# A change to a kernel

A Trainium2 kernel in Tile for eight cores. Each change is traced through the code before it is run; then its result is given, and at the end why.

## The inputs

From the reference program:

~~~python
D_MODEL = 2048
BATCH = 1
SEQ = 512
DEPTH = 1
POOL_WIDTH = D_MODEL // 2
POOL_WINDOWS = (2, 4, 8, 16)
POOL_GROUPS = len(POOL_WINDOWS)
POOL_GROUP_DIM = POOL_WIDTH // POOL_GROUPS
SB_HEAD_DIM = 128
SB_HEADS = (D_MODEL // 2) // SB_HEAD_DIM
SB_WIDTH = SB_HEADS * SB_HEAD_DIM
N_BRANCHES = 2
IN_WIDTH = POOL_WIDTH + 3 * SB_WIDTH + N_BRANCHES * D_MODEL
D_FF = 4 * D_MODEL
Q_BLOCK = 128
N_MOD = 6
EPS = 1e-6
kernel_name = "hybrid_pool_stickbreak_gated_block"
_drawn_inputs = setup_float32
def setup_float32(seed: int = 0) -> dict:
    key = jax.random.key(0)
    ks = jax.random.split(key, 20)
    f32 = jnp.float32
    L = DEPTH
    def nrm(k, shape, fan_in, gain=1.0):
        return jax.random.normal(k, shape, f32) * (gain * fan_in ** -0.5)
    return {
        "x": jax.random.normal(ks[0], (BATCH, SEQ, D_MODEL), f32),
        "c": jax.random.normal(ks[1], (BATCH, D_MODEL), f32),
        "w_ada": nrm(ks[2], (L, D_MODEL, N_MOD * D_MODEL), D_MODEL, 0.5),
        "b_ada": 0.02 * jax.random.normal(ks[3], (L, N_MOD * D_MODEL), f32),
        "norm1_w": 1.0 + 0.05 * jax.random.normal(ks[4], (L, D_MODEL), f32),
        "w_in": nrm(ks[5], (L, D_MODEL, IN_WIDTH), D_MODEL),
        "q_norm_w": 1.0 + 0.05 * jax.random.normal(ks[6], (L, SB_HEAD_DIM), f32),
        "k_norm_w": 1.0 + 0.05 * jax.random.normal(ks[7], (L, SB_HEAD_DIM), f32),
        "w_pool": nrm(ks[8], (L, POOL_GROUPS, POOL_GROUP_DIM, POOL_GROUP_DIM), POOL_GROUP_DIM),
        "pool_scale": 1.0 + 0.1 * jax.random.normal(ks[9], (L, POOL_WIDTH), f32),
        "w_a_up": nrm(ks[10], (L, POOL_WIDTH, D_MODEL), POOL_WIDTH),
        "w_b_up": nrm(ks[11], (L, SB_WIDTH, D_MODEL), SB_WIDTH),
        "w_o": nrm(ks[12], (L, D_MODEL, D_MODEL), D_MODEL),
        "norm2_w": 1.0 + 0.05 * jax.random.normal(ks[13], (L, D_MODEL), f32),
        "w_ff1": nrm(ks[14], (L, D_MODEL, D_FF), D_MODEL),
        "w_ff2": nrm(ks[15], (L, D_FF, D_MODEL), D_FF),
    }
def setup_float32(seed=0):
    import zlib
    import numpy as np
    out = dict(_drawn_inputs(seed))
    spreads = {}
    factors = {'norm1_w': 5.35, 'q_norm_w': 8.0, 'k_norm_w': 8.0, 'pool_scale': 3.803, 'norm2_w': 8.0}
    for name, (base, spread) in spreads.items():
        noise = np.random.default_rng([zlib.crc32(name.encode()), seed]).standard_normal(out[name].shape)
        drawn = base * np.exp(spread * noise) if base else spread * noise
        out[name] = __import__('jax').numpy.asarray(drawn.astype(out[name].dtype))
    for name, factor in factors.items():
        out[name] = (out[name] * factor).astype(out[name].dtype)
    return out
def setup_inputs():
    return {k: jnp.asarray(v).astype(jnp.bfloat16) for k, v in setup_float32(0).items()}
~~~

## The kernel

This version passes the check below.

~~~python
import numpy as np
import concourse.bass as bass
from concourse import mybir
BF = mybir.dt.bfloat16
F32 = mybir.dt.float32
A = mybir.AluOpType
AF = mybir.ActivationFunctionType
ET = mybir.EngineType
GROUPS = [list(range(8))]
CORES = ("core_a", "core_b", "hbm")
EPS = 1e-6
DEPTH = 4
def input_shard_spec():
    return {
        "x": (None, CORES, None),
        "w_ff1": (None, None, CORES),
        "w_ff2": (None, CORES, None),
        "w_a_up": (None, None, CORES),
        "w_b_up": (None, None, CORES),
        "w_o": (None, None, CORES),
        "norm2_w": (None, CORES),
    }
def kernel(tc, ins, outs):
    nc = tc.nc
    out = outs[0]
    x, c, w_ada, b_ada, w_in = (ins[k] for k in ("x", "c", "w_ada", "b_ada", "w_in"))
    table = np.zeros((4, 24), np.float32)
    for g, w in enumerate((2, 4, 8, 16)):
        table[g, :16] = 1.0 / np.minimum(np.arange(16) + 1, w)
        table[g, 16:21] = [1.0 / w, 1.0, g >= 1, g >= 2, g >= 3]
    pool_table = nc.inline_tensor(table, name="pool_table")
    const = tc.sbuf_pool(name="const", bufs=1)
    work = tc.sbuf_pool(name="work", bufs=2)
    wts = tc.sbuf_pool(name="wts", bufs=1)
    psum = tc.psum_pool(name="psum", bufs=8)
    SYNC = mybir.DependencyInfo(mybir.DependencyClass.Sync, mybir.DependencyReason.DATA)
    def collective(dsts, stream, sems=1):
        return tc.collective(replica_groups=GROUPS, shared_outs=dsts, sems=sems, stream=stream)
    def send(cc, i, dst, src, repeat=None, rearrange=None):
        inc = cc.remote_dma_broadcast_einops(dst, src, remote_sem=cc.sems[i], repeat=repeat, rearrange=rearrange)
        cc.wait_inc(cc.sems[i], inc, acquire=[dst])
    def exchange(dst, src, stream, repeat=None, rearrange=None):
        with collective([dst], stream) as cc:
            send(cc, 0, dst, src, repeat, rearrange)
    bulk = []
    def load(dst, src, after=None):
        inst = nc.sync.dma_start(out=dst, in_=src)
        if after is not None:
            tc.add_manual_dep(inst.ins, after.ins.name, SYNC, reason="hold a prefetch back")
        if len(bulk) >= DEPTH:
            tc.add_manual_dep(inst.ins, bulk[-DEPTH].ins.name, SYNC, reason="bound the DMA queue")
        bulk.append(inst)
        return inst
    order = tc.manual_schedule(engines={ET.PE, ET.Activation, ET.DVE, ET.SP})
    with const as cp, work as wk, wts as wp, psum as pp, order:
        def bank(shape=(128, 512), dt=F32, name="mm"):
            return pp.tile(list(shape), dt, name=name, tag="mm")
        c_row = cp.tile([16, 128], BF, name="c_row")
        xs = wk.tile([128, 1024], BF, name="xs", tag="t2", bufs=7)
        nc.scalar.dma_start(out=xs[64:128, :], in_=x[0, :, 1024:2048])
        nc.sync.dma_start(out=xs[0:64, :], in_=x[0, :, 0:1024])
        nc.scalar.dma_start(out=c_row[:], in_=c[0, :].rearrange("(k p) -> k p", p=128))
        sm_a = cp.tile([28, 128], BF, name="sm_a")
        sm_b = cp.tile([12, 128], BF, name="sm_b")
        nc.scalar.preload_act_table_set("sigmoid_and_others")
        pid = nc.sync.partition_id()
        ada_off = pid * 256 + (pid // 4) * 1024
        def load_ada(off, after=None, t=None):
            t = t if t is not None else wp.tile([128, 16, 256], BF, name="ada", tag="w8", bufs=4)
            src = w_ada[0, :, bass.ds(off, 256)].rearrange("(k p) c -> p k c", p=128)
            for s in range(0, 16, 4):
                load(t[:, s : s + 4], src[:, s : s + 4], after)
                after = None
            return t
        ada_a = load_ada(ada_off)
        ident = cp.tile([128, 128], BF, name="ident")
        ones = cp.tile([128, 128], BF, name="ones")
        ones8 = cp.tile([8, 128], F32, name="ones8")
        onesf = cp.tile([128, 128], F32, name="onesf")
        negtri = cp.tile([128, 128], BF, name="negtri")
        comb = cp.tile([128, 64], F32, name="comb")
        comb2 = cp.tile([128, 64], F32, name="comb2")
        zer = cp.tile([128, 128], BF, name="zer")
        eps1 = cp.tile([128, 1], F32, name="eps1")
        one1 = cp.tile([128, 1], F32, name="one1")
        nc.vector.memset(ones[:], 1.0)
        wsrc = wk.tile([128, 512], BF, name="wsrc", tag="t1", bufs=5)
        nc.vector.memset(wsrc[:], 0.0)
        nc.vector.memset(onesf[:], 1.0)
        nc.vector.memset(one1[:], 1.0)
        nc.vector.memset(eps1[:], EPS)
        nc.vector.memset(zer[:], 0.0)
        nc.vector.memset(ones8[:], 1.0)
        nc.gpsimd.affine_select(out=ident[:], in_=ones[:], pattern=[[-1, 128]], compare_op=A.is_equal, fill=0.0, base=0, channel_multiplier=1)
        nc.gpsimd.affine_select(out=comb[:], in_=onesf[:, 0:64], pattern=[[-1, 64]], compare_op=A.is_equal, fill=0.0, base=0, channel_multiplier=1)
        nc.gpsimd.affine_select(out=comb2[:], in_=onesf[:, 0:64], pattern=[[-1, 64]], compare_op=A.is_equal, fill=0.0, base=-64, channel_multiplier=1)
        nc.gpsimd.affine_select(out=negtri[:], in_=zer[:], pattern=[[-1, 128]], compare_op=A.is_gt, fill=-30000.0, base=0, channel_multiplier=1)
        nc.vector.tensor_add(comb[:], comb[:], comb2[:])
        ps_warm = bank(name="ps_warm")
        def warm_pe(n):
            for _ in range(n):
                nc.tensor.matmul(ps_warm[:], lhsT=ones[:], rhs=wsrc[:], start=True, stop=True)
        ps_c = bank((128, 16), BF, name="ps_c")
        nc.tensor.transpose(ps_c[:], c_row[:], ident[0:16, 0:16])
        sig_c = cp.tile([128, 16], F32, name="sig_c")
        nc.scalar.activation(sig_c[:], ps_c[:], AF.Sigmoid)
        cT = cp.tile([128, 16], BF, name="cT")
        nc.vector.tensor_tensor(cT[:], ps_c[:], sig_c[:], A.mult)
        sq_x = wk.tile([128, 1024], BF, name="sq_x", tag="t2", bufs=7)
        ss_x = cp.tile([128, 1], F32, name="ss_x")
        nc.scalar.activation(sq_x[:], xs[:], AF.Square, accum_out=ss_x[:])
        nc.scalar.preload_act_table_set("natural_log_exp_and_others")
        dg = cp.tile([128, 64], F32, name="dg")
        nc.vector.tensor_scalar(dg[:], comb[:], ss_x[:], None, A.mult)
        ps_x = bank((128, 8, 128), BF, name="ps_x")
        for b in range(8):
            nc.tensor.transpose(ps_x[:, b, :], xs[:, b * 128 : b * 128 + 128], ident[:])
        ps_r = bank((128, 64), F32, name="ps_r")
        nc.tensor.matmul(ps_r[:], lhsT=onesf[:], rhs=dg[:], start=True, stop=True)
        warm_pe(4)
        rx = cp.tile([128, 64], F32, name="rx")
        nc.scalar.activation(rx[:], ps_r[:], AF.Ln, bias=eps1[:], scale=1.0 / 2048)
        nc.scalar.activation(rx[:], rx[:], AF.Exp, scale=-0.5)
        nc.scalar.dma_start(out=sm_a[0:16, :], in_=ins["norm1_w"][0, :].rearrange("(k p) -> k p", p=128))
        mine = cp.tile([128, 16, 64], BF, name="mine")
        def make_mine(i):
            h, b = divmod(4 * i, 8)
            return nc.vector.tensor_tensor(
                mine[:, 4 * i : 4 * i + 4, :], ps_x[:, b : b + 4, h * 64 : h * 64 + 64],
                rx[:].unsqueeze(1).broadcast_to([128, 4, 64]), A.mult,
            )
        evx2 = [wp.tile([128, 2, 8, 4, 64], BF, name="evx%d" % i, tag="big8", bufs=5) for i in range(2)]
        evx = [evx2[i // 2][:, i % 2] for i in range(4)]
        evs = [cp.tile([128, 8, 2], F32, name="evs%d" % h) for h in range(2)]
        w_qkvu = wp.tile([128, 16, 4, 128], BF, name="w_qkvu", tag="w16", bufs=4)
        def load_q(k, after=None):
            src = w_in[0, k * 128 : k * 128 + 128, 0:4096].rearrange("p (j n c) -> p j n c", j=4, c=128)
            load(w_qkvu[:, k], src[:, :, bass.ds(pid, 1), :].rearrange("p j n c -> p j (n c)"), after)
        def gemv(wt, name):
            ps = bank((128, 2), F32, name="ps_" + name)
            for b in range(2):
                for k in range(16):
                    nc.tensor.matmul(
                        ps[:, b : b + 1], lhsT=wt[:, k, b * 128 : b * 128 + 128], rhs=cT[:, k : k + 1],
                        start=k == 0, stop=k == 15,
                    )
            return ps
        sTa = cp.tile([128, 28], F32, name="sTa")
        hT = wp.tile([128, 16, 512], BF, name="hT", tag="h16", bufs=1)
        ps4 = [bank(name="ps_p%d" % j) for j in range(4)]
        g1s = []
        def modulate(k):
            h, b = divmod(k, 8)
            src = evx[k // 4][:, :, k % 4, :]
            dst = hT[:, k, :].rearrange("p (r t) -> p r t", r=8)
            sh = evs[h][:, 0:4, :].rearrange("p r b -> p (r b)")
            if k % 2 == 0:
                nc.vector.tensor_scalar(dst, src, g1s[h][:, b : b + 1], sh[:, b : b + 1], A.mult, A.add)
            else:
                nc.scalar.activation(dst, src, AF.Identity, bias=sh[:, b : b + 1], scale=g1s[h][:, b : b + 1])
        def project(k):
            for j in range(4):
                nc.tensor.matmul(ps4[j][:], lhsT=w_qkvu[:, k, j, :], rhs=hT[:, k, :], start=k == 0, stop=k == 15)
        with collective(evx + [t[:] for t in evs], "x", sems=6) as cc:
            def send_x(i):
                send(cc, i, evx[i], mine[:, 4 * i : 4 * i + 4, :], repeat="R p k t -> S p R k t")
            def mod_piece(h, wt):
                ps = gemv(wt, "ada%d" % h)
                m = cp.tile([128, 2], F32, name="m%d" % h)
                inst = nc.vector.tensor_add(m[:], ps[:], sTa[:, 16 + 2 * h : 18 + 2 * h])
                send(cc, 4 + h, evs[h][:], m[:], repeat="R p b -> S p R b")
                g1 = cp.tile([128, 8], F32, name="g1%d" % h)
                nc.vector.scalar_tensor_tensor(
                    g1[:], evs[h][:, 4:8, :].rearrange("p r b -> p (r b)"), 1.0, sTa[:, 8 * h : 8 * h + 8], A.add, A.mult
                )
                g1s.append(g1)
                return inst
            nc.sync.dma_start(out=sm_a[16:18, :], in_=b_ada[0, bass.ds(ada_off, 256)].rearrange("(k p) -> k p", p=128))
            load_q(0)
            load_q(1)
            first = make_mine(0)
            send_x(0)
            make_mine(1)
            send_x(1)
            nc.sync.dma_start(
                out=sm_a[18:20, :], in_=b_ada[0, bass.ds(ada_off + 1024, 256)].rearrange("(k p) -> k p", p=128)
            )
            load_q(2, first)
            load_q(3)
            ps_sa = bank((128, 20), BF, name="ps_sa")
            nc.tensor.transpose(ps_sa[:], sm_a[0:20, :], ident[0:20, 0:20])
            nc.vector.tensor_copy(sTa[:, 0:20], ps_sa[:])
            got = mod_piece(0, ada_a)
            warm_pe(8)
            ada_b = load_ada(ada_off + 1024, got)
            for k in range(4, 8):
                load_q(k)
            for k in range(4):
                modulate(k)
            make_mine(2)
            send_x(2)
            for k in range(4):
                project(k)
            for k in range(4, 8):
                modulate(k)
            make_mine(3)
            send_x(3)
            for k in range(8, 16):
                load_q(k)
            for k in range(4, 6):
                project(k)
            mod_piece(1, ada_b)
            for k in range(6, 8):
                project(k)
            for k in range(8, 16):
                modulate(k)
            for k in range(8, 16):
                project(k)
        ps_u, ps_q, ps_k, ps_v = ps4
        nc.scalar.dma_start(out=sm_b[0:8, :], in_=ins["pool_scale"][0, :].rearrange("(k p) -> k p", p=128))
        nc.scalar.dma_start(out=sm_b[8:9, :], in_=ins["q_norm_w"][:, :])
        nc.scalar.dma_start(out=sm_b[9:10, :], in_=ins["k_norm_w"][:, :])
        nc.scalar.dma_start(out=sm_b[10:12, :], in_=ins["norm2_w"][0, :].rearrange("(k p) -> k p", p=128))
        xraw = wk.tile([128, 16, 64], BF, name="xraw", tag="t2", bufs=7)
        for h in range(2):
            nc.scalar.copy(xraw[:, h * 8 : h * 8 + 8, :], ps_x[:, :, h * 64 : h * 64 + 64])
        xoT = cp.tile([128, 8, 2, 64], BF, name="xoT")
        exchange(xoT[:], xraw[:], "r", rearrange="R p (S b) t -> S p R b t")
        ptab = cp.tile([128, 24], F32, name="ptab")
        nc.sync.dma_start(out=ptab[:], in_=pool_table[bass.ds(pid // 2, 1), :].broadcast_to([128, 24]))
        for j in range(4):
            nc.sync.dma_start(
                out=sm_a[20 + 2 * j : 22 + 2 * j, :],
                in_=b_ada[0, bass.ds(pid * 256 + (2 + j) * 2048, 256)].rearrange("(k p) -> k p", p=128),
            )
        w_gate = wp.tile([128, 16, 2, 256], BF, name="w_gate", tag="w16", bufs=4)
        for j in range(2):
            src = w_in[0, :, bass.ds(pid * 256 + 4096 + j * 2048, 256)].rearrange("(k p) c -> p k c", p=128)
            for k in range(0, 16, 4):
                load(w_gate[:, k : k + 4, j, :], src[:, k : k + 4])
        wpool = wp.tile([128, 4, 2, 256], BF, name="wpool")
        for g in range(0, 4, 2):
            load(wpool[:, g : g + 2], ins["w_pool"][0, g : g + 2].rearrange("g (b p) e -> p g b e", p=128))
        w_up = wp.tile([128, 2, 8, 256], BF, name="w_up", tag="w8", bufs=4)
        for j, nm in enumerate(("w_a_up", "w_b_up")):
            src = ins[nm][0].rearrange("(k p) c -> p k c", p=128)
            for k in range(0, 8, 4):
                load(w_up[:, j, k : k + 4], src[:, k : k + 4])
        ada_rest = {}
        w_gen = wp.tile([128, 2, 16, 256], BF, name="w_gen", tag="w16", bufs=4)
        ada_rest[1] = load_ada(pid * 256 + 3 * 2048, t=w_gen[:, 0])
        ada_rest[0] = load_ada(pid * 256 + 2 * 2048)
        w_o = wp.tile([128, 16, 256], BF, name="w_o", tag="w8", bufs=4)
        src = ins["w_o"][0].rearrange("(k p) c -> p k c", p=128)
        for k in range(0, 16, 4):
            load(w_o[:, k : k + 4], src[:, k : k + 4])
        ada_rest[2] = load_ada(pid * 256 + 4 * 2048)
        w_ff1 = [wp.tile([128, 8, 1024], BF, name="w_ff1", tag="w16", bufs=4) for _ in range(2)]
        src = ins["w_ff1"][0].rearrange("(k p) c -> p k c", p=128)
        for mh in range(2):
            for k in list(range(0, 16, 2)):
                load(
                    w_ff1[k // 8][:, k % 8 : k % 8 + 2, mh * 512 : mh * 512 + 512],
                    src[:, k : k + 2, mh * 512 : mh * 512 + 512],
                )
        ada_rest[3] = load_ada(pid * 256 + 5 * 2048, t=w_gen[:, 1])
        gates = wp.tile([128, 4, 512], F32, name="gates", tag="big8", bufs=5)
        ps_gate = {}
        def gate_mm(j, k0, k1):
            if k0 == 0:
                ps_gate[j] = bank(name="ps_g")
            for kb in range(k0, k1):
                nc.tensor.matmul(
                    ps_gate[j][:], lhsT=w_gate[:, kb, j // 2, (j % 2) * 128 : (j % 2) * 128 + 128], rhs=hT[:, kb, :],
                    start=kb == 0, stop=kb == 15,
                )
        def gate_out(j):
            nc.vector.tensor_copy(gates[:, j, :], ps_gate[j][:])
        ub = [wk.tile([128, 528], F32, name="u%d" % j, tag="t2", bufs=7) for j in range(3)]
        for t in ub:
            nc.gpsimd.memset(t[:, 0:16], 0.0)
        sqs = []
        for ps in (ps_q, ps_k):
            sq = wk.tile([128, 512], BF, name="sq_qk", tag="t1", bufs=5)
            nc.scalar.activation(sq[:], ps[:], AF.Square)
            sqs.append(sq)
        nc.vector.tensor_copy(ub[0][:, 16:528], ps_u[:])
        vT = wk.tile([128, 512], BF, name="vT", tag="t1", bufs=5)
        nc.vector.tensor_copy(vT[:], ps_v[:])
        cur = [ub[0], ub[1]]
        pooled = cp.tile([128, 512], BF, name="pooled")
        def pool_step(j):
            d = 1 << j
            nc.vector.scalar_tensor_tensor(
                cur[1][:, 16:528], cur[0][:, 16 - d : 528 - d], ptab[:, 17 + j : 18 + j], cur[0][:, 16:528],
                A.mult, A.add,
            )
            cur[:] = [cur[1], ub[2] if j % 2 == 0 else ub[1]]
        def pool_end():
            nc.vector.scalar_tensor_tensor(
                pooled[:, 16:512], cur[0][:, 32:528], ptab[:, 16:17], ub[0][:, 32:528], A.mult, A.subtract
            )
            nc.vector.tensor_tensor(cur[0][:, 16:32], cur[0][:, 16:32], ptab[:, 0:16], A.mult)
            nc.vector.tensor_tensor(pooled[:, 0:16], cur[0][:, 16:32], ub[0][:, 16:32], A.subtract)
        pool_step(0)
        pool_step(1)
        gate_mm(0, 0, 5)
        rs = []
        for sq in sqs:
            ps_ss = bank(name="ps_ss")
            nc.tensor.matmul(ps_ss[:], lhsT=ones[:], rhs=sq[:], start=True, stop=True)
            r = wk.tile([128, 512], F32, name="r_qk", tag="t2", bufs=7)
            nc.scalar.activation(r[:], ps_ss[:], AF.Ln, bias=eps1[:], scale=1.0 / 128)
            nc.scalar.activation(r[:], r[:], AF.Exp, scale=-0.5)
            rs.append(r)
        ps_sb = bank((128, 12), BF, name="ps_sb")
        nc.tensor.transpose(ps_sb[:], sm_b[:], ident[0:12, 0:12])
        sTb = cp.tile([128, 12], F32, name="sTb")
        nc.vector.tensor_copy(sTb[:], ps_sb[:])
        ps_sc = bank((128, 28), BF, name="ps_sc")
        nc.tensor.transpose(ps_sc[:], sm_a[:], ident[0:28, 0:28])
        nc.vector.tensor_copy(sTa[:, 20:28], ps_sc[:, 20:28])
        wq = cp.tile([128, 1], F32, name="wq")
        nc.vector.tensor_scalar(wq[:], sTb[:, 8:9], 128.0**-0.5, None, A.mult)
        qn = cp.tile([128, 512], BF, name="qn")
        kn = cp.tile([128, 512], BF, name="kn")
        nc.vector.scalar_tensor_tensor(qn[:], ps_q[:], wq[:], rs[0][:], A.mult, A.mult)
        gate_mm(0, 5, 16)
        pool_step(2)
        nc.vector.scalar_tensor_tensor(kn[:], ps_k[:], sTb[:, 9:10], rs[1][:], A.mult, A.mult)
        pool_step(3)
        gate_out(0)
        ps_vt = bank((128, 4, 128), BF, name="ps_vt")
        for t in range(4):
            nc.tensor.transpose(ps_vt[:, t, :], vT[:, t * 128 : t * 128 + 128], ident[:])
        zb = {}
        ps_z02 = bank(name="ps_z")
        for i in (3, 2, 1, 0):
            n = (i + 1) * 128
            if i % 2:
                z = bank(name="ps_z")[:, 0:n]
            else:
                z = ps_z02[:, 128:512] if i == 2 else ps_z02[:, 0:128]
            nc.tensor.matmul(z, lhsT=qn[:, i * 128 : n], rhs=kn[:, 0:n], start=True, stop=False)
            nc.tensor.matmul(z[:, i * 128 : n], lhsT=ident[:], rhs=negtri[:], start=False, stop=True)
            zb[i] = z
        av = {}
        def soft(i):
            n = (i + 1) * 128
            e = wk.tile([128, 512], F32, name="att_e", tag="t2", bufs=7)
            nc.scalar.activation(e[:, 0:n], zb[i], AF.Abs)
            nc.scalar.activation(e[:, 0:n], e[:, 0:n], AF.Exp, scale=-1.0)
            nc.scalar.activation(e[:, 0:n], e[:, 0:n], AF.Ln, bias=one1[:])
            nc.vector.scalar_tensor_tensor(e[:, 0:n], zb[i], 0.0, e[:, 0:n], A.max, A.add)
            cs = wk.tile([128, 512], F32, name="att_cs", tag="t2", bufs=7)
            rev = e[:, 0:n][:, ::-1]
            nc.vector.tensor_tensor_scan(cs[:, 0:n][:, ::-1], rev, rev, 0.0, A.add, A.max)
            nc.vector.tensor_tensor(cs[:, 0:n], zb[i], cs[:, 0:n], A.subtract)
            av[i] = cs
        def expo(i):
            n = (i + 1) * 128
            a = wk.tile([128, 512], BF, name="att_a", tag="t1", bufs=5)
            nc.scalar.activation(a[:, 0:n], av[i][:, 0:n], AF.Exp)
            av[i] = a
        o_sb = cp.tile([128, 512], BF, name="o_sb")
        v_sb = cp.tile([128, 4, 128], BF, name="v_sb")
        def attend_t(i):
            ps_t = bank((128, 4, 128), BF, name="ps_at")
            for j in range(i + 1):
                nc.tensor.transpose(ps_t[:, j, :], av[i][:, j * 128 : j * 128 + 128], ident[:])
            aT = wk.tile([128, 4, 128], BF, name="aT", tag="t1", bufs=5)
            nc.vector.tensor_copy(aT[:, 0 : i + 1, :], ps_t[:, 0 : i + 1, :])
            av[i] = aT
        def attend_v(i):
            ps_o = bank((128, 128), F32, name="ps_o")
            for j in range(i + 1):
                nc.tensor.matmul(ps_o[:], lhsT=v_sb[:, j, :], rhs=av[i][:, j, :], start=j == 0, stop=j == i)
            nc.vector.tensor_copy(o_sb[:, i * 128 : i * 128 + 128], ps_o[:])
        soft(3)
        pool_end()
        ev_p = cp.tile([128, 8, 64], BF, name="ev_p")
        exchange(ev_p[:], pooled[:], "p", rearrange="R p (S t) -> S p R t")
        nc.vector.tensor_copy(v_sb[:], ps_vt[:])
        gate_mm(1, 0, 16)
        soft(2)
        expo(3)
        gate_out(1)
        gate_mm(2, 0, 4)
        attend_t(3)
        soft(1)
        expo(2)
        gate_mm(2, 4, 8)
        attend_v(3)
        attend_t(2)
        gate_mm(2, 8, 12)
        soft(0)
        expo(1)
        attend_v(2)
        attend_t(1)
        expo(0)
        gate_mm(2, 12, 16)
        attend_v(1)
        attend_t(0)
        gate_out(2)
        gate_mm(3, 0, 4)
        attend_v(0)
        ev_o = wp.tile([128, 8, 512], BF, name="ev_o", tag="big8", bufs=5)
        exchange(ev_o[:], o_sb[:], "o", repeat="R p t -> S p R t")
        ps_m = bank((128, 8, 64), F32, name="ps_m")
        for eb in range(8):
            g = eb // 2
            for b in range(2):
                nc.tensor.matmul(
                    ps_m[:, eb, :], lhsT=wpool[:, g, b, (eb % 2) * 128 : (eb % 2) * 128 + 128],
                    rhs=ev_p[:, 2 * g + b, :], start=b == 0, stop=b == 1,
                )
        mixed = cp.tile([128, 8, 64], BF, name="mixed")
        nc.vector.tensor_tensor(mixed[:], ps_m[:], sTb[:, 0:8].unsqueeze(2).broadcast_to([128, 8, 64]), A.mult)
        ev_m = wp.tile([128, 8, 8, 64], BF, name="ev_m", tag="big8", bufs=5)
        exchange(ev_m[:], mixed[:], "p", repeat="R p k t -> S p R k t")
        gate_mm(3, 4, 16)
        gate_out(3)
        sg = gates
        for j in (0, 2, 1, 3):
            nc.scalar.activation(sg[:, j, :], gates[:, j, :], AF.Sigmoid)
        nc.scalar.preload_act_table_set("natural_log_exp_and_others")
        mods = {}
        def gemv_rest(j):
            ps = gemv(ada_rest[j], "adr%d" % j)
            m = cp.tile([128, 2], F32, name="mod%d" % j)
            nc.vector.tensor_add(m[:], ps[:], sTa[:, 20 + 2 * j : 22 + 2 * j])
            mods[j] = m
        gemv_rest(1)
        sh2 = cp.tile([128, 2], BF, name="sh2")
        nc.vector.tensor_copy(sh2[:], mods[1][:])
        ev_sh2 = cp.tile([128, 8, 2], BF, name="ev_sh2")
        exchange(ev_sh2[:], sh2[:], "s", repeat="R p b -> S p R b")
        ev_mg = []
        for cb in range(2):
            ps_ya = bank(name="ps_ya")
            for k in range(8):
                nc.tensor.matmul(
                    ps_ya[:].rearrange("p (r t) -> p r t", r=8), lhsT=w_up[:, 0, k, cb * 128 : cb * 128 + 128],
                    rhs=ev_m[:, :, k, :], start=k == 0, stop=k == 7,
                )
            t1 = wk.tile([128, 512], F32, name="mg1", tag="t2", bufs=7)
            nc.vector.tensor_tensor(t1[:], ps_ya[:], sg[:, cb, :], A.mult)
            ps = bank(name="ps_yb")
            for k in range(8):
                nc.tensor.matmul(
                    ps[:], lhsT=w_up[:, 1, k, cb * 128 : cb * 128 + 128], rhs=ev_o[:, k, :], start=k == 0, stop=k == 7
                )
            t2 = wk.tile([128, 512], F32, name="mg2", tag="t2", bufs=7)
            nc.vector.tensor_tensor(t2[:], ps[:], sg[:, 2 + cb, :], A.mult)
            mg = wk.tile([128, 512], BF, name="mg", tag="t1", bufs=5)
            nc.vector.tensor_add(mg[:], t1[:], t2[:])
            ev = wp.tile([128, 8, 512], BF, name="ev_mg", tag="big8", bufs=5)
            exchange(ev[:], mg[:], "m%d" % cb, repeat="R p t -> S p R t")
            ev_mg.append(ev)
        gemv_rest(0)
        gemv_rest(2)
        gate1, scale2 = mods[0], mods[2]
        g2 = cp.tile([128, 2], F32, name="g2")
        nc.vector.scalar_tensor_tensor(g2[:], scale2[:], 1.0, sTb[:, 10:12], A.add, A.mult)
        gg = cp.tile([128, 2], F32, name="gg")
        nc.vector.tensor_tensor(gg[:], g2[:], gate1[:], A.mult)
        xog = cp.tile([128, 2, 512], BF, name="xog")
        for cb in range(2):
            nc.vector.tensor_scalar(
                xog[:, cb, :].rearrange("p (r t) -> p r t", r=8), xoT[:, :, cb, :], g2[:, cb : cb + 1], None, A.mult
            )
        ps_w = [bank(name="ps_w") for _ in range(2)]
        for k in range(8):
            for cb in range(2):
                nc.tensor.matmul(
                    ps_w[cb][:], lhsT=w_o[:, 2 * k, cb * 128 : cb * 128 + 128], rhs=ev_mg[0][:, k, :],
                    start=k == 0, stop=False,
                )
        x1b = cp.tile([128, 2, 512], BF, name="x1b")
        ev_x1 = [wp.tile([128, 8, 512], BF, name="ev_x1%d" % cb, tag="big8", bufs=5) for cb in range(2)]
        sqs = []
        for cb in range(2):
            for k in range(8):
                nc.tensor.matmul(
                    ps_w[cb][:], lhsT=w_o[:, 2 * k + 1, cb * 128 : cb * 128 + 128], rhs=ev_mg[1][:, k, :],
                    start=False, stop=k == 7,
                )
            x1g = wk.tile([128, 512], BF, name="x1g", tag="t1", bufs=5)
            nc.vector.scalar_tensor_tensor(x1g[:], ps_w[cb][:], gg[:, cb : cb + 1], xog[:, cb, :], A.mult, A.add)
            exchange(ev_x1[cb][:], x1g[:], "m%d" % cb, repeat="R p t -> S p R t")
            x1 = wk.tile([128, 512], F32, name="x1", tag="t2", bufs=7)
            nc.vector.scalar_tensor_tensor(
                x1[:].rearrange("p (r t) -> p r t", r=8), ps_w[cb][:].rearrange("p (r t) -> p r t", r=8),
                gate1[:, cb : cb + 1], xoT[:, :, cb, :], A.mult, A.add,
            )
            sq = wk.tile([128, 512], BF, name="sq_x1", tag="t1", bufs=5)
            nc.scalar.activation(sq[:], x1[:], AF.Square)
            sqs.append(sq)
            nc.scalar.copy(x1b[:, cb, :], x1[:])
        ps_b = bank((128, 8), F32, name="ps_b")
        for m in range(8):
            for kb in range(16):
                nc.tensor.matmul(
                    ps_b[:, m : m + 1], lhsT=w_ff1[kb // 8][:, kb % 8, m * 128 : m * 128 + 128],
                    rhs=ev_sh2[:, kb // 2, kb % 2 : kb % 2 + 1], start=kb == 0, stop=kb == 15,
                )
        b1 = cp.tile([128, 8], F32, name="b1")
        nc.vector.tensor_copy(b1[:], ps_b[:])
        w_ff2 = [wp.tile([128, 4, 2048], BF, name="w_ff2", tag="w16", bufs=4) for _ in range(2)]
        src = ins["w_ff2"][0].rearrange("(k p) c -> p k c", p=128)
        for k in range(8):
            for hf in range(2):
                load(w_ff2[k // 4][:, k % 4, hf * 1024 : hf * 1024 + 1024], src[:, k, hf * 1024 : hf * 1024 + 1024])
        fT = wp.tile([128, 8, 512], BF, name="fT", tag="h16", bufs=1)
        ps_f = {}
        def ff1_mm(m, piece):
            if piece == 0:
                ps_f[m] = bank(name="ps_f")
            for k in range(8):
                kb = 2 * k + piece
                nc.tensor.matmul(
                    ps_f[m][:], lhsT=w_ff1[kb // 8][:, kb % 8, m * 128 : m * 128 + 128], rhs=ev_x1[piece][:, k, :],
                    start=piece == 0 and k == 0, stop=piece == 1 and k == 7,
                )
        def ff1_out(m):
            t = wk.tile([128, 512], F32, name="ft", tag="t2", bufs=7)
            nc.vector.tensor_tensor(t[:], ps_f[m][:], r2[:], A.mult)
            nc.vector.tensor_scalar(t[:], t[:], b1[:, m : m + 1], 0.0, A.add, A.max)
            nc.scalar.activation(fT[:, m, :], t[:], AF.Square)
        for m in range(2):
            ff1_mm(m, 0)
        ps_s2 = bank((1, 512), F32, name="ps_s2")
        for cb in range(2):
            nc.tensor.matmul(ps_s2[:], lhsT=ones[:, 0:1], rhs=sqs[cb][:], start=cb == 0, stop=cb == 1)
        s2 = wk.tile([1, 512], F32, name="s2", tag="t2", bufs=7)
        nc.vector.tensor_copy(s2[:], ps_s2[:])
        ev_s2 = wk.tile([8, 512], F32, name="ev_s2", tag="t2", bufs=7)
        exchange(ev_s2[:], s2[:], "s", repeat="R o t -> S (R o) t")
        for m in range(2, 4):
            ff1_mm(m, 0)
        ps_r2 = bank(name="ps_r2")
        nc.tensor.matmul(ps_r2[:], lhsT=ones8[:], rhs=ev_s2[:], start=True, stop=True)
        r2 = cp.tile([128, 512], F32, name="r2")
        nc.scalar.activation(r2[:], ps_r2[:], AF.Ln, bias=eps1[:], scale=1.0 / 2048)
        nc.scalar.activation(r2[:], r2[:], AF.Exp, scale=-0.5)
        for m in range(4):
            ff1_mm(m, 1)
            ff1_out(m)
        gemv_rest(3)
        dgate2 = cp.tile([128, 2, 128], BF, name="dgate2")
        for b in range(2):
            nc.vector.tensor_scalar(dgate2[:, b, :], ident[:], mods[3][:, b : b + 1], None, A.mult)
        for m in range(4, 8):
            ff1_mm(m, 0)
            ff1_mm(m, 1)
            ff1_out(m)
        chunks = [(0, 128), (128, 128), (256, 128), (384, 64), (448, 64)]
        recvs = {}
        def ff2(tb):
            t0, n = chunks[tb]
            part_t = wk.tile([128, 2048], BF, name="part", tag="x4", bufs=2)
            part = part_t[:, 0 : 16 * n].rearrange("p (o t) -> p o t", o=16)
            for og in range(4):
                ps = bank((128, 4, 128), F32, name="ps_f2")
                for o4 in range(4):
                    o = og * 4 + o4
                    for m in range(8):
                        nc.tensor.matmul(
                            ps[:, o4, 0:n], lhsT=w_ff2[m // 4][:, m % 4, o * 128 : o * 128 + 128],
                            rhs=fT[:, m, t0 : t0 + n], start=m == 0, stop=m == 7,
                        )
                if og % 2 == 0:
                    nc.vector.tensor_copy(part[:, og * 4 : og * 4 + 4, :], ps[:, :, 0:n])
                else:
                    nc.scalar.copy(part[:, og * 4 : og * 4 + 4, :], ps[:, :, 0:n])
            recv_t = wp.tile([128, 2048], BF, name="recv", tag="w8", bufs=4)
            recv = recv_t[:, 0 : 16 * n].rearrange("p (r b t) -> p r b t", r=8, b=2)
            exchange(recv, part, "f%d" % (tb % 2), rearrange="R p (S b) t -> S p R b t")
            recvs[tb] = recv
        def finish(tb):
            t0, n = chunks[tb]
            recv = recvs[tb]
            ps = bank((128, 256), F32, name="ps_fin")
            for b in range(2):
                for r in range(8):
                    nc.tensor.matmul(
                        ps[0:n, b * 128 : b * 128 + 128], lhsT=recv[:, r, b, :], rhs=dgate2[:, b, :],
                        start=r == 0, stop=False,
                    )
                nc.tensor.matmul(
                    ps[0:n, b * 128 : b * 128 + 128], lhsT=x1b[:, b, t0 : t0 + n], rhs=ident[:], start=False, stop=True
                )
            ob = wk.tile([128, 256], BF, name="ob")
            nc.scalar.copy(ob[0:n], ps[0:n])
            ev_out = wp.tile([128, 8, 256], BF, name="ev_out", tag="w8", bufs=4)
            exchange(ev_out[0:n], ob[0:n], "g%d" % (tb % 2), repeat="R p f -> S p R f")
            nc.sync.dma_start(out=out[0, t0 : t0 + n, :], in_=ev_out[0:n].rearrange("p r f -> p (r f)"))
        for tb in range(len(chunks)):
            ff2(tb)
            if tb:
                finish(tb - 1)
        finish(len(chunks) - 1)
~~~

## The check

Each version is built for the chip and then run in the instruction-level simulator with its race detector on. The run must end, and the outputs must be finite and agree with the reference within bounds. A version can fail by a data race, a semaphore race, a deadlock, NaN or inf, wrong values, a read of memory that it has not written, or a refusal by the build. The simulator fills memory that was never written with NaN and refuses most reads of bytes that still belong to an earlier tile. Tile gives a tile its slot at its first write; tiles of one tag take their slots in the order in which the code first writes them, while other ready work may be reordered; a deadlock over slots is found when the kernel is built.

## Change 1, to the kernel above

~~~diff
--- before.py
+++ after.py
@@ -205,8 +205,23 @@
                 modulate(k)
             make_mine(3)
             send_x(3)
+            ptab = cp.tile([128, 24], F32, name="ptab")
+            b_rest = b_ada[0, 4096:12288].rearrange("(j n c) -> j n c", j=4, n=8)[:, bass.ds(pid, 1), :].rearrange(
+                "j n (k p) -> j (n k) p", p=128
+            )
+            small = [
+                (ptab[:], pool_table[bass.ds(pid // 2, 1), :].broadcast_to([128, 24])),
+                (sm_a[20:24, :], b_rest[:, 0, :]),
+                (sm_a[24:28, :], b_rest[:, 1, :]),
+                (sm_b[0:8, :], ins["pool_scale"][0, :].rearrange("(k p) -> k p", p=128)),
+                (sm_b[8:9, :], ins["q_norm_w"][:, :]),
+                (sm_b[9:10, :], ins["k_norm_w"][:, :]),
+                (sm_b[10:12, :], ins["norm2_w"][0, :].rearrange("(k p) -> k p", p=128)),
+            ]
             for k in range(8, 16):
                 load_q(k)
+                if k >= 9:
+                    nc.sync.dma_start(out=small[k - 9][0], in_=small[k - 9][1])
             for k in range(4, 6):
                 project(k)
             mod_piece(1, ada_b)
@@ -217,22 +232,11 @@
             for k in range(8, 16):
                 project(k)
         ps_u, ps_q, ps_k, ps_v = ps4
-        nc.scalar.dma_start(out=sm_b[0:8, :], in_=ins["pool_scale"][0, :].rearrange("(k p) -> k p", p=128))
-        nc.scalar.dma_start(out=sm_b[8:9, :], in_=ins["q_norm_w"][:, :])
-        nc.scalar.dma_start(out=sm_b[9:10, :], in_=ins["k_norm_w"][:, :])
-        nc.scalar.dma_start(out=sm_b[10:12, :], in_=ins["norm2_w"][0, :].rearrange("(k p) -> k p", p=128))
         xraw = wk.tile([128, 16, 64], BF, name="xraw", tag="t2", bufs=7)
         for h in range(2):
             nc.scalar.copy(xraw[:, h * 8 : h * 8 + 8, :], ps_x[:, :, h * 64 : h * 64 + 64])
         xoT = cp.tile([128, 8, 2, 64], BF, name="xoT")
         exchange(xoT[:], xraw[:], "r", rearrange="R p (S b) t -> S p R b t")
-        ptab = cp.tile([128, 24], F32, name="ptab")
-        nc.sync.dma_start(out=ptab[:], in_=pool_table[bass.ds(pid // 2, 1), :].broadcast_to([128, 24]))
-        for j in range(4):
-            nc.sync.dma_start(
-                out=sm_a[20 + 2 * j : 22 + 2 * j, :],
-                in_=b_ada[0, bass.ds(pid * 256 + (2 + j) * 2048, 256)].rearrange("(k p) -> k p", p=128),
-            )
         w_gate = wp.tile([128, 16, 2, 256], BF, name="w_gate", tag="w16", bufs=4)
         for j in range(2):
             src = w_in[0, :, bass.ds(pid * 256 + 4096 + j * 2048, 256)].rearrange("(k p) c -> p k c", p=128)
@@ -428,7 +432,7 @@
         def gemv_rest(j):
             ps = gemv(ada_rest[j], "adr%d" % j)
             m = cp.tile([128, 2], F32, name="mod%d" % j)
-            nc.vector.tensor_add(m[:], ps[:], sTa[:, 20 + 2 * j : 22 + 2 * j])
+            nc.vector.tensor_add(m[:], ps[:], sTa[:, 20 + j : 28 : 4])
             mods[j] = m
         gemv_rest(1)
         sh2 = cp.tile([128, 2], BF, name="sh2")
~~~

### Trace

1. Hunks in order.
   - Hunk 1, inside the "x" collective: the `ptab` tile (const pool, [128, 24] F32) is created earlier. A view `b_rest` of `b_ada` and a list `small` of seven (dst, src) pairs are added. The `load_q(8..15)` loop issues one pair on `nc.sync` for each k >= 9. Targets are `ptab`, `sm_a[20:28]` and `sm_b[0:12]`.
   - Hunk 2: the four ACT-queue DMAs into `sm_b`, the old `ptab` DMA and the four `sm_a` DMAs of two rows each are removed.
   - Hunk 3: `gemv_rest` reads `sTa[:, 20 + j : 28 : 4]` instead of `sTa[:, 20 + 2 * j : 22 + 2 * j]`.
   No PSUM bank, exchange semaphore or rotating pool tag is changed.

2. Loop count. `if k >= 9` with k in 8..15:
   - k=8 issues only `load_q(8)`.
   - k=9 issues `small[0]`, `ptab`.
   - k=12 issues `small[3]`, `sm_b[0:8]`.
   - k=15 issues `small[6]`, `sm_b[10:12]`.
   Seven trips meet seven entries, indices 0 to 6, so no entry is lost and no index is out of range.

3. Does `b_rest` name the right bytes? `b_ada[0, 4096:12288]` holds 8192 elements. With j=4 and n=8, c is 256, so the strides are j 2048, n 256, c 1. `bass.ds(pid, 1)` adds pid*256. Splitting c as `(k p)` with p=128 gives k=2 at stride 128.
   - The merge `(n k)` has n of count 1 and stride 256 = 2*128, so it is a regular dimension of count 2. The shape is [4, 2, 128].
   - Element (j, k, p) lies at 4096 + 2048j + 256pid + 128k + p.
   - The old source was `pid * 256 + (2 + j) * 2048` plus 128k + p, which is the same address.
   - Last case: pid=7, j=3, k=1, p=127 gives 4096+6144+1792+128+127 = 12287, the last element of the row. Bounds hold.

4. Destination shapes. `b_rest[:, 0, :]` is [4, 128] and goes to `sm_a[20:24, :]`. `b_rest[:, 1, :]` goes to `sm_a[24:28, :]`. Row 20+j therefore holds (j, k=0) and row 24+j holds (j, k=1).
   - The last dimension is contiguous on both sides and dim 0 steps one partition, as the Trainium skill's DMA page asks of an SBUF-side pattern.
   - The dtypes are bf16 on both sides, so no cast is asked of an SP-issued DMA.
   - The layout did change, from pairs (20+2j, 21+2j) to (20+j, 24+j), so every reader must follow.

5. Readers of the new layout. `nc.tensor.transpose(ps_sc[:], sm_a[:], ident[0:28, 0:28])` turns row r into column r, and `nc.vector.tensor_copy(sTa[:, 20:28], ps_sc[:, 20:28])` keeps the column numbers.
   - The slice `20 + j : 28 : 4` gives j=0: 20, 24; j=1: 21, 25; j=2: 22, 26; j=3: 23, 27. There are two columns each time, matching `m` [128, 2] and `ps` [128, 2].
   - Column 20+j pairs with gemv block b=0 (k=0), and 24+j with b=1 (k=1).
   - Other uses of `sTa` are `16 + 2 * h : 18 + 2 * h`, which ends at 20, and `8 * h : 8 * h + 8`, which ends at 16. No reader keeps the old layout.

6. Is the strided operand legal? It is fp32 in SBUF with a free-dimension step of 4 elements, start column 20 to 23, 4-byte aligned, on the Vector engine. The other input is PSUM, so exactly one tensor comes from PSUM, within the skill's limit of one. The output is SBUF fp32. A mode change at two elements affects only speed. Legal.

7. Writers before first reads.
   - `sm_b`: rows 0:8 come from `pool_scale` (1024 = 8*128), row 8 from `q_norm_w`, row 9 from `k_norm_w`, and rows 10:12 from the 256-element shard of `norm2_w`. All 12 rows are written before `nc.tensor.transpose(ps_sb[:], sm_b[:], ...)`, in program text and under the same name.
   - `ptab`: written at k=9. Its first read is `ptab[:, 17 + j : 18 + j]` in `pool_step(0)`, later in the text.
   - `sm_a[20:28]`: written at k=10 and 11, read by the `ps_sc` transpose later.
   The dependency tracker sees each as an ordinary read after write on tile bytes, and the wait is placed at the reader.

8. Could the early `sm_a[20:28]` writes disturb the earlier read `ps_sa`? That transpose takes `sm_a[0:20, :]`, partitions 0 to 19. The new writes touch 20 to 27. Even if the tile were tracked more coarsely, the write would only wait for a transpose traced before `mod_piece(0, ada_a)`. The transpose's inputs are the ACT DMA of rows 0:16 and the two SP DMAs of rows 16:20, all issued before the new ones. No cycle and no race.

9. Could the SP queue now block? The in-order SP stream becomes `load_q(8)`, `load_q(9)`, ptab, `load_q(10)`, and so on to `load_q(15)`, `sm_b[10:12]`.
   - The small DMAs bypass `load`, so `bulk` is not extended, and `bulk[-DEPTH]` still means the fourth earlier weight load. Each of these `load_q` still waits only on an earlier SP DMA.
   - The small DMAs write const tiles not used before, so no slot release is needed: each has its own name in a `bufs=1` pool.
   - None of these SP DMAs waits on something issued later. The removed ACT DMAs carried no explicit waits or increments, and ACT goes straight to the `xraw` copies.

10. Does issuing them inside the open collective matter? The sends take `cc.sems[i]` explicitly, with indices 0 to 5 used by `send_x` and `mod_piece`. The small DMAs name none of these and write no shared output. The same block already contains local SP DMAs into `sm_a[16:20]` and weight loads. No extra increment reaches a collective semaphore.

11. Completion order. The skill warns that DMAs on one engine are not FIFO and that only a full count of the right semaphore means landed. Two small DMAs never write the same bytes, and none reads what another wrote, so order among them is irrelevant. Each consumer's wait is generated by Tile from the tracked dependency. No hand-written wait counts these small DMAs; `add_manual_dep` names instructions.

12. Register use. `pid` comes from `nc.sync.partition_id()`, and the three dynamic DMAs (`ptab` and two on `b_rest`) are issued on `nc.sync`. The moved `sm_b` loads use static addresses, so the engine change needs no register elsewhere. `pid // 2` was already computed for sync. `ptab`'s source has the same broadcast shape as before, and a repeating source is allowed.

13. Space. `ptab` is the same tile made earlier in a pool held for the whole kernel, and the other destinations already existed. No growth.

14. Weighing. The riskiest new access is the re-laid bias read. It closes on `sTa[:, 20 + j : 28 : 4]` selecting exactly rows 20+j and 24+j as written by `small[1]` and `small[2]`. The remaining doubt is builder acceptance of the combined split and merge in `b_rest`; its strides 256 = 2*128 make a regular pattern. No fault follows from the steps, so the forecast is that the version passes.

Verdict before the run: it passes the check (chance of passing: 92 in 100).

### Result

The version passed the check.

## Why change 1 passed

A near version read memory that it had not written, or went out of bounds:

~~~text
concourse.bass_interp.WorkerFailure: Worker process crashed during simulation: 1 (exit code 1), 2 (exit code 1), 3 (exit code 1), 4 (exit code 1), 5 (exit code 1), 7 (exit code 1), 8 (exit code 1)
Worker 1 raised ValueError: sm_a_113: access pattern [[256, 4], [1, 256]] at element offset 2560, with 2-byte elements, spans bytes [0, 512) of each partition, counted from the tensor's first byte there, but the tensor's bytes there are [0, 256). On trn2 a run past the end does not wrap into the next partition: it lands on whatever is allocated after the tensor in the same one. Keep the access inside the tensor, or allocate one tensor that covers the whole range
[cut]
~~~

From that version to this one:

~~~diff
--- before.py
+++ after.py
@@ -207,11 +207,11 @@
             send_x(3)
             ptab = cp.tile([128, 24], F32, name="ptab")
+            b_rest = b_ada[0, 4096:12288].rearrange("(j n c) -> j n c", j=4, n=8)[:, bass.ds(pid, 1), :].rearrange(
+                "j n (k p) -> j (n k) p", p=128
+            )
             small = [
                 (ptab[:], pool_table[bass.ds(pid // 2, 1), :].broadcast_to([128, 24])),
-                (
-                    sm_a[20:28, :].rearrange("(j k) p -> j k p", k=2),
-                    b_ada[0, 4096:12288].rearrange("(j n c) -> j n c", j=4, n=8)[:, bass.ds(pid, 1), :]
-                    .rearrange("j n (k p) -> j (n k) p", p=128),
-                ),
+                (sm_a[20:24, :], b_rest[:, 0, :]),
+                (sm_a[24:28, :], b_rest[:, 1, :]),
                 (sm_b[0:8, :], ins["pool_scale"][0, :].rearrange("(k p) -> k p", p=128)),
                 (sm_b[8:9, :], ins["q_norm_w"][:, :]),
@@ -221,6 +221,6 @@
             for k in range(8, 16):
                 load_q(k)
-                if k >= 10:
-                    nc.sync.dma_start(out=small[k - 10][0], in_=small[k - 10][1])
+                if k >= 9:
+                    nc.sync.dma_start(out=small[k - 9][0], in_=small[k - 9][1])
             for k in range(4, 6):
                 project(k)
@@ -433,5 +433,5 @@
             ps = gemv(ada_rest[j], "adr%d" % j)
             m = cp.tile([128, 2], F32, name="mod%d" % j)
-            nc.vector.tensor_add(m[:], ps[:], sTa[:, 20 + 2 * j : 22 + 2 * j])
+            nc.vector.tensor_add(m[:], ps[:], sTa[:, 20 + j : 28 : 4])
             mods[j] = m
         gemv_rest(1)
~~~

The place most likely to break was the load of the last four bias pieces, which now takes two DMAs into `sm_a` rather than four. Each destination, `sm_a[20:24, :]` and `sm_a[24:28, :]`, moves to another partition only through dim 0 and stays inside the 256-byte row. Row 20+j then holds piece j's first 128 values and row 24+j its second.

The near version wrote `sm_a[20:28, :].rearrange("(j k) p -> j k p", k=2)`. Its k dimension steps one whole partition in a later dim. The message shows the pattern folded to `[[256, 4], [1, 256]]`, a 512-byte run in a row of 256 bytes, and refuses it. The SBUF and DMA pages of the Trainium skill state the same rule: only dim 0 chooses the partition, and a run past the row's end does not wrap into the next one.

Because the rows were re-laid, the reader had to follow. `sTa[:, 20 + j : 28 : 4]` picks columns 20+j and 24+j, the pair that belongs to piece j. The list also grew from six entries to seven, and `k >= 9` with `small[k - 9]` gives seven trips.

On a chip. No chip run of this version is shown, and a pass in the simulator leaves that open.

The trace in hindsight. The forecast was right. Steps 3 to 5 decided it: the address of element (j, k, p) equals the old source, dim 0 alone steps partitions, and the reader's columns match the rows. Step 2's count of seven trips for seven entries is correct. One statement is false: step 9 says "The small DMAs write const tiles not used before", but rows 0 to 19 of `sm_a` had already been loaded and read by the `ps_sa` transpose, as step 8 says. Its conclusion that no slot release is needed still holds, because `sm_a` has its own name in the `bufs=1` pool and is the same tile throughout. The pass settles step 14's doubt about the split and merge in `b_rest`, and, for the simulator, the strided read of step 6.

To carry over. When several small DMAs into SBUF rows are merged, check that each destination steps partitions in dim 0 only and stays inside its row, and that every reader follows the new row order.
